# A change to a kernel

A Trainium2 kernel in raw Bass. Each change is traced through the code before it is run; then its result is given, and at the end why.

## The inputs

From the reference program:

~~~python
D_MODEL = 1024
BATCH = 1
SEQ = 128
DEPTH = 2
DEC_BATCH = 1
DEC_SEQ = 1024
PAST_LEN = 128
GRID_W = 64
HEAD_DIM = 64
N_EVEN = (DEPTH + 1) // 2
N_ODD = DEPTH // 2
Q_BLOCK = 128
A_HEADS = D_MODEL // 128
A_KV_HEADS = A_HEADS // 4
A_WINDOW = 128
A_BLOCK = 128
ROPE_BASE = 10000.0
HY_CH = D_MODEL // 2
HY_ORDER = 2
HY_SHORT = 3
HY_EMB = 33
HY_FILT_W = 64
HY_FAST_DECAY = 0.3
HY_SLOW_DECAY = 1.5
HY_DECAY_TARGET = 1e-2
HY_SHIFT = 0.05
C_HEADS = D_MODEL // 128
C_SHORT = 3
C_CHUNK = 64
D_HEADS = D_MODEL // 128
NA_KH_MAX = 8
NA_KW = 16
N_EXPERTS = 16
EC_CAPACITY = 2
MOE_D_FF = D_MODEL
EPS = 1e-6
NEG_INF = -1e30
A_Q_W = A_HEADS * HEAD_DIM
A_KV_W = A_KV_HEADS * HEAD_DIM
EVEN_IN = A_Q_W + 2 * A_KV_W + 3 * HY_CH
EVEN_MIX = A_Q_W + HY_CH
C_W = C_HEADS * HEAD_DIM
D_W = D_HEADS * HEAD_DIM
ODD_IN = 4 * C_W + 4 * C_HEADS + 3 * D_W
ODD_MIX = C_W + D_W
kernel_name = 'hybrid_diffusion_trunk_step'
~~~

The reference program's inputs, by name, type and shape:

~~~text
x_prompt: float32 [1, 128, 1024]
x_sample: float32 [1, 1024, 1024]
cache_attn_k: float32 [1, 1, 128, 2, 64]
cache_attn_v: float32 [1, 1, 128, 2, 64]
state_delta: float32 [1, 1, 2, 8, 64, 64]
cache_na_k: float32 [1, 1, 128, 8, 64]
cache_na_v: float32 [1, 1, 128, 8, 64]
c: float32 [1, 1024]
c_ctx: float32 [1024]
w_ada: float32 [2, 1024, 6144]
b_ada: float32 [2, 6144]
norm_mix: float32 [2, 1024]
norm_ffn: float32 [2, 1024]
norm_final: float32 [1024]
even_w_in: float32 [1, 1024, 2304]
even_w_out: float32 [1, 1024, 1024]
attn_sink: float32 [1, 8]
hy_conv_w: float32 [1, 3, 1536]
hy_conv_b: float32 [1, 1536]
hy_w1: float32 [1, 33, 64]
hy_b1: float32 [1, 64]
hy_w2: float32 [1, 64, 64]
hy_b2: float32 [1, 64]
hy_w3: float32 [1, 64, 2048]
hy_freq: float32 [1, 64]
hy_skip: float32 [1, 2, 512]
odd_w_in: float32 [1, 1024, 3616]
odd_w_out: float32 [1, 1024, 1024]
gdn_conv_w: float32 [1, 3, 1536]
gdn_a_log: float32 [1, 2, 8]
gdn_dt_bias: float32 [1, 2, 8]
gdn_norm: float32 [1, 64]
na_rpb: float32 [1, 8, 15, 31]
moe_router: float32 [2, 1024, 16]
moe_w_gate: float32 [2, 16, 1024, 1024]
moe_w_up: float32 [2, 16, 1024, 1024]
moe_w_down: float32 [2, 16, 1024, 1024]
~~~

## The kernel

This version passes the check below. Parts that the changes do not touch are left out, as marked.

~~~python
import math
from contextlib import ExitStack
import numpy as np
import concourse.bass as bass
from concourse import mybir
F32 = mybir.dt.float32
U32 = mybir.dt.uint32
F32R = mybir.dt.float32r
ALU = mybir.AluOpType
ACT = mybir.ActivationFunctionType
AX = mybir.AxisListType
P = 128
D = 1024
KD = D // P
TS = 1024
TP = 128
T = TS + TP
NT = T // P
NTS = TS // P
HD = 64
BANK = 512
EPS = 1e-6
NEG = -1e30
GRID_W = 64
MIX = 512
CONV = 3 * MIX
CC = CONV // P
# ... lines 28 to 30 left out
E = 16
CAP_S = 2 * TS // E
CAP_P = 2 * TP // E
SLOTS = CAP_S + CAP_P
class Link:
    def __init__(self, eng, sem, base=0):
        self.eng, self.sem, self.base, self.n = eng, sem, base, 0
# ... lines 38 to 59 left out
    def sb(self, name, shape, dt=F32):
        return self.ctx.enter_context(self.nc.sbuf_tensor(f"{self.name}_{name}", shape, dt))
    def ps(self, name, shape, dt=F32):
        return self.ctx.enter_context(self.nc.psum_tensor(f"{self.name}_{name}", shape, dt))
    def sem(self, name):
        self.sems.append(self.ctx.enter_context(self.nc.semaphore(f"{self.name}_{name}")))
        return self.sems[-1]
# ... lines 67 to 73 left out
def all_rows(ap, rows=P):
# ... lines 75 to 84 left out
        at = base + per_cond * c
# ... lines 86 to 89 left out
    def __init__(self, s, nc, keep, l, n, x, hT, make_hT=True):
        self.nc, self.keep, self.l, self.n, self.x, self.hT = nc, keep, l, n, x, hT
        self.sq = s.sb("sq", [P, D])
        self.ss = s.sb("ss", [P, NT])
        self.rstd = s.sb("rstd", [P, NT])
        self.eps = s.sb("eps", [P, 1])
        self.banks = [s.ps(f"turn{i}", [P, BANK]) for i in range(2)]
        self.ready = s.sem("x_ready")
        self.eps_set = s.sem("eps_set")
        self.squared = s.sem("squared")
        self.rooted = s.sem("rooted")
        self.scaled = s.sem("xn_done")
        self.rec = s.sem("rstd_done")
        self.turned = s.sem("turned")
        self.taken = s.sem("hT_done")
    def scalar(self, act, wait_x):
        nc = self.nc
        for at, width, _ in token_groups():
# ... lines 108 to 121 left out
        at, width, _ = token_groups()[group]
# ... lines 123 to 130 left out
        for at, width, _ in token_groups():
# ... lines 132 to 142 left out
        for at, width, c in token_groups()[groups]:
# ... lines 144 to 150 left out
def load_x(sp, io, x, sems, source, only=None):
    for t in range(NT) if only is None else [only]:
        src = source["x"][t * P:(t + 1) * P, :] if "x" in source else (
            source["xs"][t * P:(t + 1) * P, :] if t < NTS else source["xp"])
        sp.dma_start(x[:, t, :], src).then_inc(sems[t], 16)
def three_passes(nc, out, lhs, rhs, ks, first=True, last=True):
    passes = [(k, a, b) for k in ks for a, b in ((0, 0), (0, 1), (1, 0))]
    for n, (k, a, b) in enumerate(passes):
        mm = nc.tensor.matmul(out, lhs(a, k), rhs(b, k), start=first and n == 0, stop=last and n == len(passes) - 1)
# ... lines 160 to 162 left out
def project(nc, io, keep, l, spare=None):
# ... lines 164 to 168 left out
    TG = T // 3
# ... lines 170 to 195 left out
        squares = hT_low[:, :, (NT - 1) * P:]
        ss = s.sb("ss", [P, NT])
        rstd = s.sb("rstd", [P, NT])
        eps = s.sb("eps", [P, 1])
        turn_bank = [s.ps(f"turn{i}", [P, BANK]) for i in range(2)]
        eps_set, squared, rooted, recip, scaled, turned, taken = (
            s.sem(n) for n in ("eps_set", "squared", "rooted", "recip", "scaled", "turned", "taken"))
# ... lines 203 to 457 left out
def attention(nc, io, keep, l, spare=None):
# ... lines 459 to 462 left out
    with Stage(nc, f"attn{l}") as s:
        tok = s.sb("tok", [P, NT, tmw])
        QT = s.sb("QT", [P, 4, T])
        KT = s.sb("KT", [P, nkc, T])
        CKT = s.sb("CKT", [P, nkc, P])
        ck = None if even else s.sb("ck", [P, kw])
        cv = s.sb("cv", [P, kw])
        SB = 8 if even else 2
# ... lines 471 to 482 left out
def attention_units(nc, io, keep, plan, m):
    l, even, W, groups, pairs = plan.l, plan.even, plan.W, plan.groups, plan.pairs
    units = [u for pair in pairs for u in pair]
    tok, QT, KT, CKT, ck, cv, sink, sc_sb, SB, nkc, kw, tmw = (m[x] for x in ("tok", "QT", "KT", "CKT", "ck", "cv", "sink", "sc_sb", "SB", "nkc", "kw", "tmw"))
# ... lines 487 to 497 left out
    with Stage(nc, f"attnrun{l}") as s:
# ... lines 499 to 521 left out
        roped, chain, k_turned, q_turned, k_taken, q_taken = (s.sem(n) for n in ("roped", "rope_step", "k_turned", "q_turned", "k_taken", "q_taken"))
        sink_set, zeros_set, mid_edge, mid_set, trig_in = (s.sem(n) for n in ("sink_set", "zeros_set", "mid_edge", "mid_set", "trig_in"))
        MW = BANK // 2
# ... lines 525 to 929 left out
        rows = s.sb("rows", [2, FIRST])
# ... lines 931 to 951 left out
        at = 2 * NTS * 512
# ... lines 953 to 958 left out
        bk = [s.ps(f"b{i}", [P, BANK]) for i in range(2)]
# ... lines 960 to 962 left out
        cond_in, small_in, ident_in, silu_done = s.sem("cond_in"), s.sem("small_in"), s.sem("ident_in"), s.sem("silu_done")
        row_done, rows_out, flat_in = s.sem("row_done"), s.sem("rows_out"), s.sem("flat_in")
        row_mm, turned, gain_done = s.sem("row_mm"), s.sem("turned"), s.sem("gain_done")
# ... lines 966 to 1209 left out
        self.at = (0, TS)[i]
        self.half = self.L // 2
        self.rows = min(self.half, P)
# ... lines 1213 to 1235 left out
        conv = s.sb("conv", [P, TS])
# ... lines 1237 to 1244 left out
        folded, turned, turn_taken, dft_done, prod_done, y_done, inv_done, odd_done, conv_done, u_done = (
            s.sem(n) for n in ("folded", "turned", "turn_taken", "dft_done", "prod_done", "y_done", "inv_done", "odd_done", "conv_step", "u_done"))
# ... lines 1247 to 1505 left out
CUT_ROOM = 8
# ... lines 1507 to 1528 left out
    def fetch(self, nc, io, keep, e):
        nc.gpsimd.indirect_dma_start(out=self.xg[e % 2][:], out_offset=None, in_=io["xn"],
                                     in_offset=bass.IndirectOffsetOnAxis(ap=keep.slot_s[:, e:e + 1], axis=0)).then_inc(self.xg_in[e % 2], 16)
# ... lines 1532 to 1535 left out
def mix_out(nc, io, keep, l, wall, split, tokens):
    w = io["even_w_out" if l == 0 else "odd_w_out"][0].rearrange("(k p) n -> p k n", p=P)
    with Stage(nc, f"out{l}") as s:
# ... lines 1539 to 1553 left out
        ss = s.sb("ss", [P, NT])
        rstd = s.sb("rstd", [P, NT])
        eps = s.sb("eps", [P, 1])
# ... lines 1557 to 1560 left out
        LATE = 32
# ... lines 1562 to 1568 left out
        top = s.sb("top", [E, SLOTS])
        idxf = s.sb("idxf", [E, SLOTS])
        acc = [s.ps(f"acc{i}", [P, 2, BANK]) for i in range(2)]
        turn_bank = [s.ps(f"turn{i}", [P, BANK]) for i in range(2)]
        rt = [s.ps(f"rt{i}", [P, BANK]) for i in range(2)]
# ... lines 1574 to 1576 left out
        gate_in, wr_in, cleared, parts_set, shift_done = (s.sem(n) for n in ("gate_in", "wr_in", "cleared", "parts_set", "shift_done"))
        acc_done, gated, x_done = s.sem("acc_done"), s.sem("gated"), s.sem("x_done")
        squared, rooted, recip, xn_done = (s.sem(n) for n in ("squared", "rooted", "recip", "xn_done"))
        turned, taken, taken_last = s.sem("turned"), s.sem("taken"), s.sem("taken_last")
# ... lines 1581 to 1584 left out
        top_step, top_done, topp_done, slots_turned, slotsp_turned, slots_set, slotsp_set = (
# ... lines 1586 to 1593 left out
        def _(sp):
# ... lines 1595 to 1598 left out
            def load_x_ring(t):
# ... lines 1600 to 1603 left out
                src = io["x_of"][l]
# ... lines 1605 to 1649 left out
        def _(pe):
# ... lines 1651 to 1738 left out
            shares_back(2)
            pe.wait_ge(topp_done, 1)
# ... lines 1741 to 1746 stand in the diff
                    pe.wait_ge(taken, 2 * NTS)
                else:
                    pe.wait_ge(xp_set, n - 1)
                for i in range(2):
                    for g in range(E // PG):
# ... lines 1752 to 1761 stand in the diff
                act.wait_ge(mix_in[t % RAW], 16 * (t // RAW + 1))
                if t >= 2:
                    act.wait_ge(acc_done, t - 1)
                nc.scalar.activation(split.mix[0][t % 2][:], split.mix_raw[t % RAW][:], ACT.Copy).then_inc(mix_up, 1)
            def take_turned(t):
                for f in range(2):
                    act.wait_ge(turned, 2 * t + f + 1)
                    nc.scalar.activation(xT[:, 4 * f:4 * f + 4, t * P:(t + 1) * P], turn_bank[f][:].rearrange("p (k t) -> p k t", t=P), ACT.Copy).then_inc(taken, 1)
            def root(t):
                act.wait_ge(x_done, t + 1)
                if t == 0:
                    act.wait_ge(cleared, 1)
# ... lines 1774 to 1816 left out
            for n in range(4):
                act.wait_ge(xp_turned, n + 1)
                for i in range(2):
                    k = 2 * n + i
                    ins = nc.scalar.activation(tokens.xpT[:, k].rearrange("p g c -> p (g c)"), turn_bank[n % 2][:, 2 * i * P:(2 * i + 2) * P], ACT.Identity,
                                               bias=co[:, 1, k:k + 1], scale=co[:, 0, k:k + 1])
                ins.then_inc(xp_set, 1)
        @blk.gpsimd
        def _(pool):
# ... lines 1826 to 1837 left out
            for g in range(E // PG):
# ... lines 1839 to 1846 stand in the diff
            def add_tile(t):
# ... lines 1848 to 1854 left out
            def reciprocal(t):
                dve.wait_ge(rooted, t + 1)
                nc.vector.reciprocal(rstd[:, t:t + 1], rstd[:, t:t + 1]).then_inc(recip, 1)
# ... lines 1858 to 1871 left out
            def take_shares(g):
                dst = (aff[0:E, :], aff[LATE:LATE + E, :], affp[:])[g]
# ... lines 1874 to 1892 left out
            for c in range(2):
                co = keep.coef[:, l, 1, c]
                nc.vector.tensor_tensor(w_mod[:, c], wr[:], co[:, 0, :].unsqueeze(2).broadcast_to([P, KD, E]), ALU.mult)
                ins = nc.vector.tensor_tensor(shift_part[:, :, c, :], wr[:], co[:, 1, :].unsqueeze(2).broadcast_to([P, KD, E]), ALU.mult)
# ... lines 1897 to 1945 left out
def experts(nc, io, keep, l, wall, tokens):
# ... lines 1947 to 1953 left out
    with Stage(nc, f"moe{l}") as s:
# ... lines 1955 to 1961 left out
        sgp = s.sb("sgp", [P, BANK])
# ... lines 1963 to 1969 left out
        small_bank, turn_bank = s.ps("small", [P, BANK]), s.ps("turn", [P, BANK])
# ... lines 1971 to 1976 left out
        ys_done, yp_done, row_in, cleared = s.sem("ys_done"), s.sem("yp_done"), s.sem("row_in"), s.sem("cleared")
        blk = s.block()
        NF = 2
        def turned(k, e=1):
            return (Y[:, 0, :] if e == 0 and k >= 4 else turn_bank)[:, (k % 4) * P:(k % 4 + 1) * P]
        @blk.sync
        def _(sp):
            sp.dma_start(rowg[:], all_rows(io["mrow"][l, 0, 5 * D:6 * D])).then_inc(row_in, 16)
            for q in range(4):
                src = io["mrow"][l, 1, 5 * D + 256 * q:5 * D + 256 * (q + 1)]
                sp.dma_start(rowgp[32 * q:32 * (q + 1), :], all_rows(src, 32)).then_inc(row_in, 16)
            for n, chunk in enumerate(order):
# ... lines 1989 to 1992 left out
        def _(pool):
            def fetch(e):
                tokens.fetch(nc, io, keep, e)
            def add_back(e):
# ... lines 1997 to 2002 stand in the diff
            for e in range(E):
                if e + 4 < E:
                    pool.wait_ge(x_turned, NF * (e + 3))
                    fetch(e + 4)
# ... lines 2007 to 2011 left out
        def _(pe):
# ... lines 2013 to 2031 left out
            def turn_hp(e):
                pe.wait_ge(hp_done, e + 1)
                pe.wait_ge(hT_cut, 2 * e + 2)
                for f in range(4):
                    mm = nc.tensor.transpose(turn_bank[:, f * 64:f * 64 + 48], hp[64:112, f * P:(f + 1) * P], keep.ident[64:112, 64:112])
                mm.then_inc(hp_turned, 1)
            def big(bank, stat, e, m, k):
                n = place[e, m, k]
                pe.wait_ge(w_cut, n + 1)
                cut = (w_high[n % CUT_ROOM], w_low[n % CUT_ROOM])
                for i, (a, b) in enumerate(((0, 0), (0, 1), (1, 0))):
                    for half in range(2):
                        mm = nc.tensor.matmul(bank[:, half, :], stat[a][:, k, :], cut[b][:, half * BANK:(half + 1) * BANK],
# ... lines 2045 to 2050 stand in the diff
                    pe.wait_ge(hpT_done, e + 1)
                    pe.wait_ge(hp_done, min(e + 2, E))
                    if e == E - 1:
                        pe.wait_ge(yp_done, E - 1)
                for k in ks:
                    for q in range(4):
                        if down:
                            n = place[e, "d", k]
                            out, stat, w = small_bank[32 * q:32 * q + CAP_P, 0:256], hpT[:, k // 4, k % 4, :], raw_rows(wall, n)[:, 256 * q:256 * q + 256]
                        else:
                            n = place[e, "gu"[q // 2], k]
                            out, stat, w = small_bank[32 * q:32 * q + CAP_P, :], xpT[:, k, e // PG, CAP_P * (e % PG):CAP_P * (e % PG + 1)], raw_rows(wall, n)[:, BANK * (q % 2):BANK * (q % 2 + 1)]
                        nc.tensor.matmul(out, stat, w, start=k == 0, stop=k == KD - 1, tile_position=(0, 32 * q)).then_inc(small_done, 1)
            def down(e):
# ... lines 2065 to 2069 left out
                    if k == 5:
                        small_rows(e, range(0, 4), True)
# ... lines 2072 to 2078 stand in the diff
                    pe.wait_ge(h_done, e)
                for k in range(KD):
# ... lines 2081 to 2100 left out
        def _(act):
            def silu(e):
                act.wait_ge(big_done, place[e, "u", KD - 1] + 1)
                if e:
                    act.wait_ge(h_done, e)
                nc.scalar.activation(sg[:], G[:].rearrange("p a n -> p (a n)"), ACT.Silu).then_inc(sg_done, 1)
                act.wait_ge(small_done, 4 * (small[e, "u", KD - 1] + 1))
                if e:
                    act.wait_ge(hp_done, e)
                nc.scalar.activation(sgp[64:64 + CAP_P, :], small_bank[0:CAP_P, :], ACT.Silu)
                nc.scalar.activation(sgp[96:96 + CAP_P, :], small_bank[32:32 + CAP_P, :], ACT.Silu).then_inc(sgp_done, 1)
            def round_h(e, half):
                act.wait_ge(h_turned, 2 * e + half + 1)
                nc.scalar.activation(hT_high[:, 4 * half:4 * half + 4, :], turn_bank[:].rearrange("p (f t) -> p f t", f=4), ACT.Copy).then_inc(hT_up, 1)
            def take_hp(e):
                act.wait_ge(hp_turned, e + 1)
                src = turn_bank[:, 0:256].rearrange("p (f a c) -> p a f c", f=4, a=2)[:, :, :, 0:CAP_P]
                nc.scalar.activation(hpT[:], src, ACT.Copy).then_inc(hpT_done, 1)
            def round_tokens(e):
                act.wait_ge(x_set, NF * (e + 1))
                nc.scalar.activation(xT_high[e % 2][:], xT[:], ACT.Copy).then_inc(x_up, 1)
# ... lines 2122 to 2136 stand in the diff
                    silu(0)
                if m == "g" and e and k in (2, 3):
# ... lines 2139 to 2150 left out
        def _(dve):
            def set_tokens(e, i):
                dve.wait_ge(x_turned, NF * e + i + 1)
                if e and i == 0:
                    dve.wait_ge(x_cut, e + 1)
                co = keep.coef[:, l, 1, 0]
                for k in range(4 * i, 4 * i + 4):
                    ins = nc.vector.tensor_scalar(xT[:, k, :], turned(k, e), co[:, 0, k:k + 1], co[:, 1, k:k + 1], ALU.mult, ALU.add)
                ins.then_inc(x_set, 1)
# ... lines 2160 to 2162 left out
            def cut_first(i):
                dve.wait_ge(x_up, i + 1)
                part = slice(4 * i, 4 * i + 4)
                nc.vector.tensor_tensor(xT_low[0][:, part], xT[:, part], xT_high[0][:, part].bitcast(F32), ALU.subtract).then_inc(x_cut, 1)
# ... lines 2167 to 2179 left out
            def results(e):
# ... lines 2181 to 2185 left out
                for q in range(4):
                    rows = slice(32 * q, 32 * q + CAP_P)
                    ins = nc.vector.scalar_tensor_tensor(yp[e % 2][:, 256 * q:256 * q + 256], small_bank[rows, 0:256], keep.gate_p[rows, e:e + 1],
                                                         rowgp[rows, :], ALU.mult, ALU.mult)
                ins.then_inc(yp_done, 1)
# ... lines 2191 to 2205 stand in the diff
                    multiply(0)
                if m == "g" and e >= 2 and k == 2:
# ... lines 2208 to 2210 left out
                if m == "g" and e + 1 < E and k == 6:
                    set_tokens(e + 1, 0)
                if (e, m, k) == (1, "g", 0):
                    set_tokens(1, 1)
# ... lines 2215 to 2225 left out
def mix_and_experts(nc, io, keep, l):
    with Stage(nc, f"ffn{l}") as s:
        tokens = Tokens(s)
# ... lines 2229 to 2233 left out
def final_norm(nc, io, keep):
    with Stage(nc, "final") as s:
        x = s.sb("x", [P, NT, D])
        sq = s.sb("sq", [P, D])
        ss = s.sb("ss", [P, NT])
        rstd = s.sb("rstd", [P, NT])
        eps = s.sb("eps", [P, 1])
        gain = s.sb("gain", [P, D])
        x_in = [s.sem(f"x_in{t}") for t in range(NT)]
        gain_in, eps_set, squared, rooted, recip, y_done, y_out = (
# ... lines 2244 to 2246 left out
        def _(sp):
# ... lines 2248 to 2251 left out
            for t in range(NT):
                sp.wait_ge(y_done, t + 1)
                dst = io["y_sample"][0, t * P:(t + 1) * P, :] if t < NTS else io["y_prompt"][0]
# ... lines 2255 to 2275 left out
HEADS = 8
HALF = P // 2
BASE = 16
NB = P // BASE
LEVELS = 3
ROWS = NT * 2 * HEADS
def delta_net(nc, io, keep):
    with Stage(nc, "gdn") as s:
        m = {}
        m["kv"] = s.sb("kv", [P, NT, 2, MIX])
        m["QT"] = s.sb("QT", [P, 4, T])
        m["KT"] = s.sb("KT", [P, 4, T])
        for n in ("beta", "g", "gc", "egc"):
            m[n] = s.sb(n, [P, NT, 2, HEADS])
        m["incl"] = s.sb("incl", [P, 2, P])
        m["joins"] = s.sb("joins", [P, LEVELS, 2, HALF])
        m["own"] = s.sb("own", [P, NB])
# ... lines 2293 to 2295 left out
        m["o"] = s.sb("o", [P, NT, MIX])
        delta_chunks(nc, io, keep, m)
# ... lines 2298 to 2307 stand in the diff
        dt_bias = s.sb("dt_bias", [P, 2, HEADS])
# ... lines 2309 to 2321 stand in the diff
            sp.dma_start(ab[:].rearrange("p t a h -> p t (a h)"), io["tm"][1][:, MIX:MIX + 32].rearrange("(t p) a -> p t a", p=P)).then_inc(ab_in, 16)
# ... lines 2323 to 2330 stand in the diff
            for d in range(2):
                for r in range(2):
                    sp.dma_start(S[64 * r:64 * r + 64, d, :, 64 * r:64 * r + 64],
                                 io["state_delta"][0, 0, d, r:8:2].rearrange("h k v -> k h v")).then_inc(s_in, 16)
            sp.wait_ge(s_in, 96)
# ... lines 2336 to 2369 stand in the diff
            act.wait_ge(gate_dve, 1)
            nc.scalar.activation(soft[:], x[:], ACT.Abs).then_inc(gate_act, 1)
            act.wait_ge(gate_act, 2)
            nc.scalar.activation(soft[:], soft[:], ACT.Exp, scale=-1.0).then_inc(gate_act, 1)
            nc.scalar.activation(a_log[:], a_log[:], ACT.Exp).then_inc(gate_act, 1)
# ... lines 2375 to 2403 stand in the diff
            nc.vector.tensor_tensor(x[:], ab[:, :, 0:2, :], rows(dt_bias), ALU.add).then_inc(gate_dve, 1)
            dve.wait_ge(gate_act, 3)
            nc.vector.tensor_scalar(soft[:], soft[:], 1.0, None, ALU.add).then_inc(gate_dve, 1)
            dve.wait_ge(gate_act, 5)
            nc.vector.scalar_tensor_tensor(x[:].rearrange("p t d h -> p (t d h)"), x[:].rearrange("p t d h -> p (t d h)"), 0.0,
                                           soft[:].rearrange("p t d h -> p (t d h)"), ALU.max, ALU.add).then_inc(gate_dve, 1)
# ... lines 2410 to 2421 stand in the diff
            nc.vector.reciprocal(ss[:], ss[:]).then_inc(recip, 1)
            dve.wait_ge(recip, 1)
# ... lines 2424 to 2442 stand in the diff
        bb = s.sb("bb", [P, NT, BASE])
        E_ = s.sb("E", [P, NT, BASE, BASE])
        M = s.sb("M", [P, NT, BASE, BASE])
        X = s.sb("X", [P, NT, BASE, BASE])
        Y = s.sb("Y", [P, NT, BASE, BASE])
        prod = s.sb("prod", [P, NT * BASE * BASE])
        pk = [s.ps(f"pk{i}", [P, HEADS, P]) for i in range(2)]
# ... lines 2450 to 2462 stand in the diff
        def _(sp):
            for i, name in enumerate(("gcT", "betaT")):
                sp.wait_ge(row_taken, i + 1)
                sp.dma_start(io[name][0:P, :], rows[:, i, :]).then_inc(row_out, 16)
                sp.dma_start(io[name][P:ROWS, :], rest[:, i, :]).then_inc(row_out, 16)
            sp.wait_ge(row_out, 64)
# ... lines 2469 to 2482 stand in the diff
            sp.wait_ge(inv_done, 1)
            for w, parts in enumerate(((X, Y), (Y, X))):
# ... lines 2485 to 2492 stand in the diff
        def _(pe):
            for i, src in enumerate((gc, beta)):
                flat = src[:].rearrange("p t d h -> p (t d h)")
                nc.tensor.transpose(pk[i][:, 0, :], flat[:, 0:P], keep.ident[:])
                nc.tensor.transpose(pk[i][0:ROWS - P, 4, :], flat[:, P:ROWS], keep.ident[:]).then_inc(row_turned, 1)
            for t in range(NT):
                at = slice(t * P, (t + 1) * P)
                for bank, src, done, taken in ((pk, KT, kk_mm, kk_taken), (pq, QT, qk_mm, qk_taken)):
                    if bank is pk and t < 2:
                        pe.wait_ge(row_taken, t + 1)
                    if t >= 2:
                        pe.wait_ge(taken, t - 1)
                    for h in range(HEADS):
                        r = slice(64 * (h % 2), 64 * (h % 2) + 64)
                        mm = nc.tensor.matmul(bank[t % 2][:, 4 * (h % 2) + h // 2, :], KT[r, h // 2, at], src[r, h // 2, at], start=True, stop=True)
                    mm.then_inc(done, 1)
        @blk.scalar
        def _(act):
            for i in range(2):
                act.wait_ge(row_turned, i + 1)
# ... lines 2513 to 2526 stand in the diff
                    nc.scalar.activation(E_[:], E_[:], ACT.Exp, scale=-1.0).then_inc(E_step, 1)
        @blk.gpsimd
        def _(pool):
# ... lines 2530 to 2532 left out
            nc.gpsimd.tensor_copy(Y[:].rearrange("p t i c -> p t (i c)")[:, :, 0:BASE * BASE:BASE + 1], bb[:]).then_inc(Y_set, 1)
# ... lines 2534 to 2548 stand in the diff
                                            gcb[:].unsqueeze(2).broadcast_to([P, NT, BASE, BASE]), ALU.subtract).then_inc(E_done, 1)
# ... lines 2550 to 2555 left out
            nc.vector.tensor_tensor(M[:], M[:], bb[:].unsqueeze(3).broadcast_to([P, NT, BASE, BASE]), ALU.mult).then_inc(M_step, 1)
# ... lines 2557 to 2564 left out
def delta_chunks(nc, io, keep, m):
    kv, QT, KT, gc, egc, incl, joins, own, S, o = (m[x] for x in ("kv", "QT", "KT", "gc", "egc", "incl", "joins", "own", "S", "o"))
# ... lines 2567 to 2571 left out
    with Stage(nc, "gdnc") as s:
        HW = [P, HEADS, P]
        E_ = [s.sb(f"E{i}", HW) for i in range(2)]
# ... lines 2575 to 2579 left out
        TT = [s.sb(f"TT{i}", HW) for i in range(3)]
        W = s.sb("W", [P, HEADS, HALF])
# ... lines 2582 to 2590 left out
        bs = s.ps("s", [P, BANK])
        bk = s.ps("k", [P, BANK])
        bq = s.ps("q", [P, BANK])
# ... lines 2594 to 2853 left out
        sq = s.sb("sq", [P, 2, MIX])
        ss = s.sb("ss", [P, NT, HEADS])
        w = s.sb("w", [P, HD])
        eps = s.sb("eps", [P, 1])
        oT = s.sb("oT", [P, 2, 4, P])
        bt = [s.ps(f"t{i}", [P, BANK]) for i in range(2)]
        zg_in, w_in, silu_done, squared, summed, eps_set, rooted, recip, step, o_done, turned, taken = (
            s.sem(n) for n in ("zg_in", "w_in", "silu_done", "squared", "summed", "eps_set", "rooted", "recip", "step", "o_done", "turned", "taken"))
# ... lines 2862 to 2918 left out
        self.ident = s.sb("ident", [P, P])
        self.coef = s.sb("coef", [P, 2, 2, 2, 2, KD])
        self.silu = s.sb("silu", [P, KD, 2])
# ... lines 2922 to 2950 left out
    none, before, after = np.zeros((P, P), f), np.where(j >= i, f(0), f(NEG)), np.where(j <= i, f(0), f(NEG))
# ... lines 2952 to 3001 left out
    return out | {"ident": np.eye(P, dtype=f), "band": band, "cos": by_tile(np.cos(angle)), "sin": by_tile(np.sin(angle)),
            "colmask": colmask}
# ... lines 3004 to 3007 left out
        io[n] = [scratch[n + "0"], scratch[n + "1"]]
    for n in ("rpbpad", "spec", "kk", "qk", "gcT", "betaT", "diag", "inv"):
        io[n] = scratch[n]
# ... lines 3011 to 3014 left out
        keep = Keep(s)
# ... lines 3016 to 3032 left out
    arrays, io, scratch, outs = {}, {}, {}, {}
# ... lines 3034 to 3036 left out
        io[name] = nc.dram_tensor(name, a.shape, F32, kind="ExternalInput").ap()
# ... lines 3038 to 3045 left out
~~~

## The check

Each version is built for the chip and then run in the instruction-level simulator with its race detector on. The run must end, and the outputs must be finite and agree with the reference within bounds. A version can fail by a data race, a semaphore race, a deadlock, NaN or inf, wrong values, a read of memory that it has not written, or a refusal by the build. The simulator fills memory that was never written with NaN and refuses most reads of bytes that still belong to an earlier tile.

## Change 1, to the kernel above

~~~diff
--- before.py
+++ after.py
@@ -1741,6 +1741,10 @@
             for n, src in enumerate((idxf, top)):
                 mm = nc.tensor.transpose(rt[1][0:CAP_P, 3 * P + n * E:3 * P + (n + 1) * E], src[:, CAP_S:SLOTS], keep.ident[0:E, 0:E])
             mm.then_inc(slotsp_turned, 1)
+            pe.wait_ge(top_done, 1)
+            for n, src in enumerate((idxf, top)):
+                mm = nc.tensor.transpose(rt[0][:, n * E:(n + 1) * E], src[:, 0:CAP_S], keep.ident[0:E, 0:E])
+            mm.then_inc(slots_turned, 1)
             pe.wait_ge(xgp_in, 16 * (E // PG))
             for n in range(4):
                 if n < 2:
@@ -1752,10 +1756,6 @@
                         k = 2 * n + i
                         mm = nc.tensor.transpose(turn_bank[n % 2][:, (2 * i + g) * P:(2 * i + g + 1) * P], xgp[g][:, k * P:(k + 1) * P], keep.ident[:])
                 mm.then_inc(xp_turned, 1)
-            pe.wait_ge(top_done, 1)
-            for n, src in enumerate((idxf, top)):
-                mm = nc.tensor.transpose(rt[0][:, n * E:(n + 1) * E], src[:, 0:CAP_S], keep.ident[0:E, 0:E])
-            mm.then_inc(slots_turned, 1)
         @blk.scalar
         def _(act):
             def round_mix(t):
@@ -1839,8 +1839,7 @@
                 nc.gpsimd.indirect_dma_start(out=xgp[g][:], out_offset=None, in_=io["xn"],
                                              in_offset=bass.IndirectOffsetOnAxis(ap=rows_p[:, g:g + 1], axis=0)).then_inc(xgp_in, 16)
             pool.wait_ge(slots_set, 1)
-            for e in range(2):
-                tokens.fetch(nc, io, keep, e)
+            tokens.fetch(nc, io, keep, 0)
         @blk.vector
         def _(dve):
             link, step = Link(dve, soft), Link(dve, top_step)
@@ -1997,6 +1996,7 @@
                 for src, rows in ((ys, keep.slot_s[:, e:e + 1]), (yp, keep.slot_p[0:CAP_P, e:e + 1])):
                     nc.gpsimd.indirect_dma_start(out=io["x"][l], out_offset=bass.IndirectOffsetOnAxis(ap=rows, axis=0),
                                                  in_=src[e % 2][:], in_offset=None, compute_op=ALU.add).then_inc(added, 16)
+            fetch(1)
             for e in range(2, 4):
                 pool.wait_ge(x_turned, NF * (e - 1))
                 fetch(e)
@@ -2045,6 +2045,8 @@
                                               start=k == 0 and i == 0, stop=k == KD - 1 and i == 2)
                 mm.then_inc(big_done, 1)
             def small_rows(e, ks, down):
+                if not down and ks[0] == 0 and e == 0:
+                    pe.wait_ge(cleared, 1)
                 if not down and ks[0] == 0 and e >= 2:
                     pe.wait_ge(yp_done, e - 1)
                 if down and ks[0] == 0:
@@ -2072,7 +2074,6 @@
                 small_rows(e, range(4, KD), True)
             for i in range(NF):
                 turn_tokens(0, i)
-            pe.wait_ge(cleared, 1)
             for e in range(E):
                 pe.wait_ge(x_cut, e + 2 if e else 1)
                 if e:
@@ -2122,15 +2123,14 @@
             def round_first(i):
                 act.wait_ge(x_set, i + 1)
                 nc.scalar.activation(xT_high[0][:, 4 * i:4 * i + 4], xT[:, 4 * i:4 * i + 4], ACT.Copy).then_inc(x_up, 1)
-            act.wait_ge(cleared, 1)
             for n, (e, m, k) in enumerate(order):
                 if n >= RAW_ROOM:
                     act.wait_ge(w_in[n % RAW_ROOM], 16 * (n // RAW_ROOM))
                 if n >= CUT_ROOM:
                     act.wait_ge(big_done, n - CUT_ROOM + 1)
                 nc.scalar.activation(w_high[n % CUT_ROOM][:], raw_rows(wall, n), ACT.Copy).then_inc(w_up, 1)
-                if n in (2, 3):
-                    round_first(n - 2)
+                if n in (1, 2):
+                    round_first(n - 1)
                 if m == "d" and k == 4 and e + 1 < E:
                     silu(e + 1)
                 if (e, m, k) == (1, "u", 1):
@@ -2191,15 +2191,16 @@
                 dve.wait_ge(big_done, place[e, "d", KD - 1] + 1)
                 nc.vector.scalar_tensor_tensor(ys[e % 2][:], Y[:].rearrange("p a n -> p (a n)"), keep.gate_s[:, e:e + 1], rowg[:],
                                                ALU.mult, ALU.mult).then_inc(ys_done, 1)
-            nc.vector.memset(small_bank[:], 0.0)
-            nc.vector.memset(sgp[:], 0.0).then_inc(cleared, 1)
             for n, (e, m, k) in enumerate(order):
+                if n == 3:
+                    nc.vector.memset(small_bank[:], 0.0)
+                    nc.vector.memset(sgp[:], 0.0).then_inc(cleared, 1)
                 dve.wait_ge(w_up, n + 1)
                 nc.vector.tensor_tensor(w_low[n % CUT_ROOM][:], raw_rows(wall, n), w_high[n % CUT_ROOM][:].bitcast(F32), ALU.subtract).then_inc(w_cut, 1)
-                if n == 2:
-                    for i in range(NF):
-                        set_tokens(0, i)
-                        cut_first(i)
+                if n < NF:
+                    set_tokens(0, n)
+                if 1 <= n <= NF:
+                    cut_first(n - 1)
                 if m == "d" and k == 4 and e + 1 < E:
                     multiply(e + 1)
                 if (e, m, k) == (1, "u", 1):
@@ -2298,10 +2299,14 @@
         delta_outputs(nc, io, keep, m)
 def delta_prepare(nc, io, keep, m):
     kv, QT, KT, beta, g, gc, egc, incl, S = (m[x] for x in ("kv", "QT", "KT", "beta", "g", "gc", "egc", "incl", "S"))
+    ORDER = [4, 5, 6, 7, 0, 1, 2, 3, 8, 9, 10, 11]
+    NORMED = 8
+    ROOM = 4
     with Stage(nc, "gdnp") as s:
         zc = s.sb("zc", [P, CC, T])
         q = s.sb("q", [P, NT, MIX])
-        sq = s.sb("sq", [P, 2, MIX])
+        squares = [s.sb(f"squares{i}", [P, T]) for i in range(ROOM)]
+        pair = s.sb("pair", [P, 2])
         ss = s.sb("ss", [P, NT, 2, HEADS])
         ab = s.sb("ab", [P, NT, 4, HEADS])
         a_log = s.sb("a_log", [P, 2, HEADS])
@@ -2309,13 +2314,16 @@
         x = s.sb("x", [P, NT, 2, HEADS])
         soft = s.sb("soft", [P, NT, 2, HEADS])
         eps = s.sb("eps", [P, 1])
-        bq, bkk, bv = ([s.ps(f"{n}{i}", [P, BANK]) for i in range(2)] for n in ("bq", "bk", "bv"))
+        there, bv = ([s.ps(f"{n}{i}", [P, BANK]) for i in range(2)] for n in ("there", "bv"))
+        back_q, back_k = s.ps("back_q", [P, BANK]), s.ps("back_k", [P, BANK])
+        bs = s.ps("bs", [P, NT, 2, HEADS])
         bg = s.ps("bg", [P, 2, NT * HEADS])
-        z_in = [s.sem(f"z_in{c}") for c in range(CC)]
+        z_in = [s.sem(f"z_in{i}") for i in range(CC)]
         ab_in, small_in, s_in, s_zero = s.sem("ab_in"), s.sem("small_in"), s.sem("s_in"), s.sem("s_zero")
-        silu_done, turned, q_taken, v_taken, squared, summed = (s.sem(n) for n in ("silu_done", "turned", "q_taken", "v_taken", "squared", "summed"))
-        rooted, recip, scaled, back, back_taken = (s.sem(n) for n in ("rooted", "recip", "scaled", "back", "back_taken"))
-        gate_act, gate_dve, g_mm, eps_set = s.sem("gate_act"), s.sem("gate_dve"), s.sem("g_mm"), s.sem("eps_set")
+        silu_done, squared, summed, pair_set = (s.sem(n) for n in ("silu_done", "squared", "summed", "pair_set"))
+        rooted, recip, turned, scaled, v_turned, v_taken = (s.sem(n) for n in ("rooted", "recip", "turned", "scaled", "v_turned", "v_taken"))
+        back, back_taken = s.sem("back"), s.sem("back_taken")
+        gate_act, gate_dve, g_mm = s.sem("gate_act"), s.sem("gate_dve"), s.sem("g_mm")
         blk = s.block()
         @blk.sync
         def _(sp):
@@ -2323,8 +2331,8 @@
             sp.dma_start(incl[:], io["incl"].rearrange("d p i -> p d i")).then_inc(small_in, 16)
             sp.dma_start(a_log[:].rearrange("p d h -> p (d h)"), all_rows(io["gdn_a_log"][0].rearrange("d h -> (d h)"))).then_inc(small_in, 16)
             sp.dma_start(dt_bias[:].rearrange("p d h -> p (d h)"), all_rows(io["gdn_dt_bias"][0].rearrange("d h -> (d h)"))).then_inc(small_in, 16)
-            for c in range(CC):
-                sp.dma_start(zc[:, c, :], io["conv"][1][c * P:(c + 1) * P, :]).then_inc(z_in[c], 16)
+            for i, c in enumerate(ORDER):
+                sp.dma_start(zc[:, c, :], io["conv"][1][c * P:(c + 1) * P, :]).then_inc(z_in[i], 16)
             sp.dma_start(m["joins"][:], io["joins"].rearrange("s d p i -> p s d i")).then_inc(s_in, 16)
             sp.dma_start(m["own"][:], io["own"]).then_inc(s_in, 16)
             sp.wait_ge(s_zero, 1)
@@ -2336,34 +2344,50 @@
         @blk.gpsimd
         def _(pool):
             nc.gpsimd.memset(S[:], 0.0).then_inc(s_zero, 1)
-            nc.gpsimd.memset(eps[:], EPS).then_inc(eps_set, 1)
         @blk.tensor
         def _(pe):
+            def turn_back(t):
+                pe.wait_ge(scaled, 2 * (t + 1))
+                if t:
+                    pe.wait_ge(back_taken, 2 * t)
+                for bank, rows in ((back_q, q[:, t, :]), (back_k, kv[:, t, 0, :])):
+                    for j in range(4):
+                        mm = nc.tensor.transpose(bank[:, j * P:(j + 1) * P], rows[:, j * P:(j + 1) * P], keep.ident[:])
+                mm.then_inc(back, 1)
+            pe.wait_ge(pair_set, 1)
+            for i, c in enumerate(ORDER[:NORMED]):
+                if i == 4:
+                    pe.wait_ge(gate_dve, 4)
+                    for d in range(2):
+                        mm = nc.tensor.matmul(bg[:, d, :], incl[:, d, :], g[:, :, d, :], start=True, stop=True)
+                    mm.then_inc(g_mm, 1)
+                pe.wait_ge(squared, i + 1)
+                of, j = divmod(c, 4)
+                for t in range(NT):
+                    mm = nc.tensor.matmul(bs[:, t, of, 2 * j:2 * j + 2], squares[i % ROOM][:, t * P:(t + 1) * P], pair[:], start=True, stop=True)
+                mm.then_inc(summed, 1)
+            for t in range(NT):
+                for of in (1, 0):
+                    if t:
+                        pe.wait_ge(scaled, 2 * t - of)
+                    for j in range(4):
+                        mm = nc.tensor.transpose(there[of][:, j * P:(j + 1) * P], zc[:, 4 * of + j, t * P:(t + 1) * P], keep.ident[:])
+                    mm.then_inc(turned, 1)
+                if t:
+                    turn_back(t - 1)
+            turn_back(NT - 1)
             pe.wait_ge(silu_done, CC)
             for t in range(NT):
                 if t >= 2:
-                    pe.wait_ge(q_taken, 2 * (t - 1))
                     pe.wait_ge(v_taken, t - 1)
-                for n, bank in enumerate((bq, bkk, bv)):
-                    for j in range(4):
-                        mm = nc.tensor.transpose(bank[t % 2][:, j * P:(j + 1) * P], zc[:, 4 * n + j, t * P:(t + 1) * P], keep.ident[:])
-                mm.then_inc(turned, 1)
-            pe.wait_ge(gate_dve, 4)
-            for d in range(2):
-                mm = nc.tensor.matmul(bg[:, d, :], incl[:, d, :], g[:, :, d, :], start=True, stop=True)
-            mm.then_inc(g_mm, 1)
-            for t in range(NT):
-                if t >= 2:
-                    pe.wait_ge(back_taken, 2 * (t - 1))
-                elif t == 0:
-                    pe.wait_ge(q_taken, 2 * NT)
-                pe.wait_ge(scaled, 2 * (t + 1))
-                for n, (bank, src) in enumerate(((bq, q[:, t, :]), (bkk, kv[:, t, 0, :]))):
-                    for j in range(4):
-                        mm = nc.tensor.transpose(bank[t % 2][:, j * P:(j + 1) * P], src[:, j * P:(j + 1) * P], keep.ident[:])
-                mm.then_inc(back, 1)
+                for j in range(4):
+                    mm = nc.tensor.transpose(bv[t % 2][:, j * P:(j + 1) * P], zc[:, 8 + j, t * P:(t + 1) * P], keep.ident[:])
+                mm.then_inc(v_turned, 1)
         @blk.scalar
         def _(act):
+            def silu(i):
+                act.wait_ge(z_in[i], 16)
+                nc.scalar.activation(zc[:, ORDER[i], :], zc[:, ORDER[i], :], ACT.Silu).then_inc(silu_done, 1)
             act.wait_ge(ab_in, 16)
             act.wait_ge(small_in, 48)
             nc.scalar.activation(beta[:], ab[:, :, 2:4, :], ACT.Sigmoid).then_inc(gate_act, 1)
@@ -2375,29 +2399,31 @@
             act.wait_ge(gate_act, 4)
             act.wait_ge(gate_dve, 2)
             nc.scalar.activation(soft[:], soft[:], ACT.Ln).then_inc(gate_act, 1)
-            for c in range(CC):
-                act.wait_ge(z_in[c], 16)
-                nc.scalar.activation(zc[:, c, :], zc[:, c, :], ACT.Silu).then_inc(silu_done, 1)
-            for t in range(NT):
-                act.wait_ge(turned, t + 1)
-                nc.scalar.activation(kv[:, t, 1, :], bv[t % 2][:], ACT.Copy).then_inc(v_taken, 1)
-                act.wait_ge(q_taken, 2 * (t + 1))
-                if t:
-                    act.wait_ge(summed, t)
-                nc.scalar.activation(sq[:, 0, :], q[:, t, :], ACT.Square)
-                nc.scalar.activation(sq[:, 1, :], kv[:, t, 0, :], ACT.Square).then_inc(squared, 1)
+            for i in range(NORMED):
+                silu(i)
+                act.wait_ge(silu_done, i + 1)
+                if i >= ROOM:
+                    act.wait_ge(summed, i - ROOM + 1)
+                nc.scalar.activation(squares[i % ROOM][:], zc[:, ORDER[i], :], ACT.Square).then_inc(squared, 1)
+            act.wait_ge(summed, NORMED)
+            act.wait_ge(pair_set, 1)
+            nc.scalar.activation(ss[:], bs[:], ACT.Sqrt, bias=eps[:]).then_inc(rooted, 1)
+            for i in range(NORMED, CC):
+                silu(i)
             act.wait_ge(gate_dve, 5)
             nc.scalar.activation(egc[:], gc[:], ACT.Exp).then_inc(gate_act, 1)
-            act.wait_ge(summed, NT)
-            act.wait_ge(eps_set, 1)
-            nc.scalar.activation(ss[:], ss[:], ACT.Sqrt, bias=eps[:]).then_inc(rooted, 1)
             for t in range(NT):
                 act.wait_ge(back, t + 1)
                 at = slice(t * P, (t + 1) * P)
-                nc.scalar.activation(QT[:, :, at], bq[t % 2][:].rearrange("p (j t) -> p j t", j=4), ACT.Copy).then_inc(back_taken, 1)
-                nc.scalar.activation(KT[:, :, at], bkk[t % 2][:].rearrange("p (j t) -> p j t", j=4), ACT.Copy).then_inc(back_taken, 1)
+                nc.scalar.activation(QT[:, :, at], back_q[:].rearrange("p (j t) -> p j t", j=4), ACT.Copy).then_inc(back_taken, 1)
+                nc.scalar.activation(KT[:, :, at], back_k[:].rearrange("p (j t) -> p j t", j=4), ACT.Copy).then_inc(back_taken, 1)
         @blk.vector
         def _(dve):
+            nc.vector.memset(eps[:], EPS)
+            for r in range(2):
+                nc.vector.memset(pair[64 * r:64 * r + 64, r:r + 1], 1.0)
+                ins = nc.vector.memset(pair[64 * r:64 * r + 64, 1 - r:2 - r], 0.0)
+            ins.then_inc(pair_set, 1)
             dve.wait_ge(ab_in, 16)
             dve.wait_ge(small_in, 48)
             rows = lambda a: a[:].unsqueeze(1).broadcast_to([P, NT, 2, HEADS])
@@ -2410,12 +2436,6 @@
             dve.wait_ge(gate_dve, 3)
             nc.vector.scalar_tensor_tensor(g[:].rearrange("p t d h -> p t (d h)"), x[:].rearrange("p t d h -> p t (d h)"), -1.0,
                                            a_log[:].rearrange("p d h -> p (d h)").unsqueeze(1).broadcast_to([P, NT, 16]), ALU.mult, ALU.mult).then_inc(gate_dve, 1)
-            for t in range(NT):
-                dve.wait_ge(turned, t + 1)
-                nc.vector.tensor_copy(q[:, t, :], bq[t % 2][:]).then_inc(q_taken, 1)
-                nc.vector.tensor_copy(kv[:, t, 0, :], bkk[t % 2][:]).then_inc(q_taken, 1)
-                dve.wait_ge(squared, t + 1)
-                nc.vector.tensor_reduce(ss[:, t].rearrange("p a h -> p (a h)"), sq[:].rearrange("p a (h d) -> p (a h) d", d=HD), axis=AX.X, op=ALU.add).then_inc(summed, 1)
             dve.wait_ge(g_mm, 1)
             nc.vector.tensor_copy(gc[:].rearrange("p t d h -> p d t h"), bg[:].rearrange("p d (t h) -> p d t h", h=HEADS)).then_inc(gate_dve, 1)
             dve.wait_ge(rooted, 1)
@@ -2424,19 +2444,18 @@
             nc.vector.tensor_scalar(ss[:, :, 0, :], ss[:, :, 0, :], HD ** -0.5, None, ALU.mult).then_inc(recip, 1)
             dve.wait_ge(recip, 2)
             for t in range(NT):
-                for a, y in ((0, q[:, t, :]), (1, kv[:, t, 0, :])):
-                    y = y.rearrange("p (h d) -> p h d", d=HD)
-                    nc.vector.tensor_tensor(y, y, ss[:, t, a, :].unsqueeze(2).broadcast_to([P, HEADS, HD]), ALU.mult).then_inc(scaled, 1)
-def own_block(a, own):
-    return (a.rearrange("p h (b c) -> p h b c", c=BASE),
-            own.rearrange("p (o b u) -> p o b u", o=1, u=1).broadcast_to([P, HEADS, NB, BASE]))
+                for of, y in ((1, kv[:, t, 0, :]), (0, q[:, t, :])):
+                    dve.wait_ge(turned, 2 * t + 2 - of)
+                    nc.vector.tensor_tensor(y.rearrange("p (h d) -> p h d", d=HD), there[of][:].rearrange("p (h d) -> p h d", d=HD),
+                                            ss[:, t, of, :].unsqueeze(2).broadcast_to([P, HEADS, HD]), ALU.mult).then_inc(scaled, 1)
+            for t in range(NT):
+                dve.wait_ge(v_turned, t + 1)
+                nc.vector.tensor_copy(kv[:, t, 1, :], bv[t % 2][:]).then_inc(v_taken, 1)
 def delta_blocks(nc, io, keep, m):
     QT, KT, gc, beta, own = (m[x] for x in ("QT", "KT", "gc", "beta", "own"))
     with Stage(nc, "gdna") as s:
-        kk = [s.sb(f"kk{i}", [P, HEADS, P]) for i in range(2)]
+        kk = s.sb("kk", [P, NT, HEADS, P])
         qk = [s.sb(f"qk{i}", [P, HEADS, P]) for i in range(2)]
-        cut = s.sb("cut", [P, HEADS, P])
-        diag = [s.sb(f"diag{i}", [P, HEADS, BASE]) for i in range(2)]
         rows = s.sb("rows", [P, 2, P])
         rest = s.sb("rest", [ROWS - P, 2, P])
         gcb = s.sb("gcb", [P, NT, BASE])
@@ -2450,13 +2469,13 @@
         pq = [s.ps(f"pq{i}", [P, HEADS, P]) for i in range(2)]
         row_turned, row_taken, row_out = s.sem("row_turned"), s.sem("row_taken"), s.sem("row_out")
         kk_mm, qk_mm, kk_taken, qk_taken = s.sem("kk_mm"), s.sem("qk_mm"), s.sem("kk_taken"), s.sem("qk_taken")
-        cut_done, diag_done = s.sem("cut_done"), s.sem("diag_done")
-        kk_out, qk_out, diag_out = ([s.sem(f"{n}{i}") for i in range(2)] for n in ("kk_out", "qk_out", "diag_out"))
+        kk_out, diag_out = s.sem("kk_out"), s.sem("diag_out")
+        qk_out = [s.sem(f"qk_out{i}") for i in range(2)]
         gcb_in, bb_in, M_in = s.sem("gcb_in"), s.sem("bb_in"), s.sem("M_in")
         E_done, E_step, Y_set, M_step, solve, inv_out = (s.sem(n) for n in ("E_done", "E_step", "Y_set", "M_step", "solve", "inv_out"))
         inv_done = s.sem("inv_done")
         blk = s.block()
-        by_head = lambda a: a[:].rearrange("p (j r) i -> p r j i", r=2)
+        by_head = lambda a: (a[:] if a is qk[0] or a is qk[1] else a).rearrange("p (j r) i -> p r j i", r=2)
         by_bank = lambda a: a[:].rearrange("p (r j) i -> p r j i", r=2)
         half = P // 2
         @blk.sync
@@ -2469,14 +2488,14 @@
             for dst, name, done in ((gcb, "gcT", gcb_in), (bb, "betaT", bb_in)):
                 sp.dma_start(dst[:], io[name].rearrange("(t r) (b i) -> (r b) t i", t=NT, i=BASE)).then_inc(done, 16)
             for t in range(NT):
-                sp.wait_ge(diag_done, t + 1)
-                sp.dma_start(io["diag"][t].rearrange("h p c -> p h c"), diag[t % 2][:]).then_inc(diag_out[t % 2], 16)
                 sp.wait_ge(kk_taken, t + 1)
-                sp.dma_start(io["kk"][t], kk[t % 2][:]).then_inc(kk_out[t % 2], 16)
+                for b in range(NB):
+                    of_block = slice(b * BASE, (b + 1) * BASE)
+                    sp.dma_start(io["diag"][t, :, of_block, :].rearrange("h p c -> p h c"), kk[of_block, t, :, of_block]).then_inc(diag_out, 16)
+                sp.dma_start(io["kk"][t], kk[:, t]).then_inc(kk_out, 16)
                 sp.wait_ge(qk_taken, t + 1)
                 sp.dma_start(io["qk"][t], qk[t % 2][:]).then_inc(qk_out[t % 2], 16)
-            for i in range(2):
-                sp.wait_ge(diag_out[i], 16 * len(range(i, NT, 2)))
+            sp.wait_ge(diag_out, 16 * NB * NT)
             for d in range(2):
                 sp.dma_start(M[half * d:half * d + half].rearrange("p t i c -> p t (i c)"),
                              io["diag"].rearrange("t h (b i) c -> (h b) t (i c)", i=BASE)).then_inc(M_in, 16)
@@ -2485,8 +2504,8 @@
                 for d in range(2):
                     sp.dma_start(io["inv"][w].rearrange("(t d h) (b i) c -> d (h b) t (i c)", t=NT, d=2, i=BASE)[d],
                                  parts[d][half * d:half * d + half].rearrange("p t i c -> p t (i c)")).then_inc(inv_out, 16)
+            sp.wait_ge(kk_out, 16 * NT)
             for i in range(2):
-                sp.wait_ge(kk_out[i], 16 * len(range(i, NT, 2)))
                 sp.wait_ge(qk_out[i], 16 * len(range(i, NT, 2)))
             sp.wait_ge(inv_out, 64)
         @blk.tensor
@@ -2513,14 +2532,9 @@
                 nc.scalar.activation(rows[:, i, :], pk[i][:, 0, :], ACT.Copy)
                 nc.scalar.activation(rest[:, i, :], pk[i][0:ROWS - P, 4, :], ACT.Copy).then_inc(row_taken, 1)
             for t in range(NT):
-                for dst, bank, mm, out, taken in ((kk, pk, kk_mm, kk_out, kk_taken), (qk, pq, qk_mm, qk_out, qk_taken)):
-                    act.wait_ge(mm, t + 1)
-                    if t >= 2:
-                        act.wait_ge(out[t % 2], 16 * (t // 2))
-                        if dst is kk:
-                            act.wait_ge(cut_done, t - 1)
-                    nc.scalar.activation(by_head(dst[t % 2]), by_bank(bank[t % 2]), ACT.Copy).then_inc(taken, 1)
-                if t == 3:
+                act.wait_ge(kk_mm, t + 1)
+                nc.scalar.activation(by_head(kk[:, t]), by_bank(pk[t % 2]), ACT.Copy).then_inc(kk_taken, 1)
+                if t == 4:
                     act.wait_ge(E_done, 1)
                     nc.scalar.activation(E_[:], E_[:], ACT.Abs).then_inc(E_step, 1)
                     act.wait_ge(E_step, 1)
@@ -2534,15 +2548,10 @@
         @blk.vector
         def _(dve):
             for t in range(NT):
-                dve.wait_ge(kk_taken, t + 1)
-                if t:
-                    dve.wait_ge(diag_done, t)
-                a, mask = own_block(kk[t % 2][:], own[:])
-                nc.vector.tensor_tensor(cut[:].rearrange("p h (b c) -> p h b c", c=BASE), a, mask, ALU.mult).then_inc(cut_done, 1)
-                dve.wait_ge(cut_done, t + 1)
+                dve.wait_ge(qk_mm, t + 1)
                 if t >= 2:
-                    dve.wait_ge(diag_out[t % 2], 16 * (t // 2))
-                nc.vector.tensor_reduce(diag[t % 2][:], cut[:].rearrange("p h (b c) -> p h c b", c=BASE), axis=AX.X, op=ALU.add).then_inc(diag_done, 1)
+                    dve.wait_ge(qk_out[t % 2], 16 * (t // 2))
+                nc.vector.tensor_copy(by_head(qk[t % 2]), by_bank(pq[t % 2])).then_inc(qk_taken, 1)
                 if t == 2:
                     dve.wait_ge(gcb_in, 16)
                     nc.vector.tensor_tensor(E_[:], gcb[:].unsqueeze(3).broadcast_to([P, NT, BASE, BASE]),
~~~

### Trace

1. Hunks in diff order.
- mix_out PE: the `rt[0]` transposes and `slots_turned` move ahead of the `xgp_in` wait.
- mix_out Pool: only `fetch(0)` remains.
- experts Pool: `fetch(1)` is issued first.
- experts PE: the `cleared` wait moves into `small_rows`.
- experts ACT: the `cleared` wait goes, and `round_first` runs at n = 1, 2.
- experts DVE: the memsets move to n == 3, with `set_tokens`/`cut_first` spread over n = 0..2.
- delta_prepare: new chunk order, `squares`, `pair`, banks `there`, `back_q`, `back_k`, `bs`; sums come from matmul; DVE scales straight from PSUM.
- `own_block` is deleted.
- delta_blocks: `kk` holds all tiles, `cut`/`diag` go, the diagonal is cut by DMA, and qk evacuation moves from ACT to DVE.

2. mix_out PE. Could `pe.wait_ge(top_done, 1)` block what DVE needs to reach `top_done`? PE has already passed `topp_done` and posted `slotsp_turned`. The work now behind the wait is `xp_turned`, whose printed consumer is ACT. `top_done` concerns `idxf`/`top`, filled by DVE; its exact lines are left out. The printed PE work still to come feeds the prompt tokens, not the top-k. No cycle shows.

3. `fetch(1)` writes `xg[1]` and adds 16 to `xg_in[1]`. `keep.slot_s` was ordered for Pool by `slots_set` in the earlier stage. The next user of `xg[1]` is `fetch(3)`, behind `x_turned >= NF * 2 = 4`, so token set 1 has been turned by then. `fetch(2)` waits for 2 and uses `xg[0]`. Any mix_out wait on `xg_in[1]` would be in lines left out.

4. experts start, by hand.
- PE turns both halves of tokens 0: `x_turned` = 2.
- ACT n=0 rounds w0. DVE n=0: `w_up` 1, `w_cut` 1, `set_tokens(0,0)`, so `x_set` 1.
- ACT n=1: w1, then `round_first(0)` waits `x_set` 1 and gives `x_up` 1.
- DVE n=1: `set_tokens(0,1)` gives `x_set` 2 before `cut_first(0)` waits `x_up` 1.
- ACT n=2: `round_first(1)` waits `x_set` 2 and gives `x_up` 2. DVE n=2: `cut_first(1)`.
- DVE n=3: memsets, `cleared` 1.

No step needs `big_done`, which ACT first asks for at n = 8. PE stopping at `cleared` in `small_rows(0, ...)` cannot stop DVE from reaching n=3. There is no cycle.

5. Who else touches `small_bank` or `sgp` before the memsets? For e = 0, `turned` uses `turn_bank` and `Y[:, 0, :]`, not `small_bank`. The first small matmul follows the new wait in PE order. ACT writes `sgp` in `silu(0)` only after `small_done` reaches its count, and those matmuls follow `cleared`; the removed ACT wait is covered through PE. The increment sits on the second memset, and VectorE is strict FIFO, so it covers the first. The chunk order inside the unprinted calls is not visible, but `start=k == 0` makes 0 the natural first chunk.

6. delta_prepare, sums. `pair` is 1 on partitions 0–63 of column 0 and 64–127 of column 1, 0 elsewhere; all four pieces are written before `pair_set`. For c = 4, `divmod` gives of = 1, j = 0: `bs[:, t, 1, 0:2]` is the [128 tokens, 2] product of `squares` with `pair`. That is the sum over 64 channels for heads 0 and 1. For c = 3 it is q, heads 6 and 7. Over eight chunks and nine tiles all 144 columns are written. `start=True` on each clears bits and not data, and nothing accumulates, so earlier columns survive.

7. Ring `squares`. ACT i=4 waits `summed` 1 and i=7 waits `summed` 4; PE posts `summed` i+1 after the nine matmuls. PE at i=4 waits `gate_dve` 4, which needs `gate_act` 5; ACT issues all five gate activations before its loop. So there is no cycle. Square waits `silu_done >= i + 1`, the same-engine read after write. `eps` comes before the memset that carries `pair_set`, and ACT waits on `pair_set` before Sqrt.

8. Turns and scaling.
- t=0: PE fills `there[1]` (`turned` 1) and `there[0]` (2); DVE waits 1 for k and 2 for q.
- t=1: PE waits `scaled` 1 before refilling `there[1]` and 2 before `there[0]`, matching the DVE order k, q.
- `turn_back(0)` waits `scaled` 2; `turn_back(1)` waits `scaled` 4 and `back_taken` 2.
- Last: `turn_back(8)` waits `scaled` 18 and `back_taken` 16.

ACT gets there after `gate_dve` 5, which DVE posts before it waits `rooted`, and ACT posts `rooted` before that wait. The zc reads are covered by `squared`, eight of them already waited for. Each multiply has one PSUM input plus `ss` in SBUF: legal. `ss` is finished behind `recip` 2.

9. V: PE waits `silu_done` 12, and t=2 waits `v_taken` 1 before reusing `bv[0]`. DVE copies after its scaling loop, which does not depend on V. Sound.

10. PSUM room: 2 + 2 + 2 + `bs` + `bg` is eight tensors, at most 8 banks. Do `bs` and `bg` (576 bytes each) share a bank? If so, DVE's copy of `bg` after `g_mm` could meet PE writing `bs` for i = 4..7, a collision by the Trainium skill's PSUM page. How `psum_tensor` places small tensors is not printed, so this stays open as a risk.

11. SBUF: prepare holds zc 55296, q 18432, squares 18432 and under 4 KiB more. Blocks holds kk 36864, qk 8192, the four 9216-byte solve arrays, prod 9216 and small ones, near 94 KB. Beside roughly 87 KB of shared tiles, both come to about 182 KB. `Keep` is partly unprinted, so the total cannot be formed, but the visible margin is wide.

12. delta_blocks diagonal. The DMA for b = 3 takes `kk[48:64, t, :, 48:64]` into `diag[t, :, 48:64, :]` as (p, h, c). The old mask-and-sum kept exactly those columns, so the values match. Partition stepping is through dim 0 only. `diag_out` totals 16 * 8 * 9, waited in full before M is loaded; partial mixing of increments is never relied on. `kk_out` is waited at 144 at the end.

13. qk on DVE: t=2 waits `qk_out[0]` 16, which SP issues after `qk_taken` 1. PE t=2 waits `qk_taken` 1 and `kk_taken` 1. ACT at t=4 waits `E_done`, posted by DVE in its t=2 trip, which needs `qk_mm` 3 and `gcb_in`; neither waits on ACT's t=4 trip. `by_head(kk[:, t])` receives an access pattern, while qk goes through `a[:]`. Banks `pk` and `pq` are separate, so ACT and DVE do not meet in one.

14. Deleted names: `sq`, `q_taken`, `eps_set`, `cut_done`, `diag_done` have no printed use left. `own_block` has none either; the delta_chunks body is left out.

15. Forecast. No printed line gives a race, a cycle or a wrong value. The riskiest new access is PE refilling the single `there[of]` bank each tile, closed by `pe.wait_ge(scaled, 2 * t - of)`. What remains is the placement of `bs` beside `bg` and the unprinted lines. The version is expected to pass.

Verdict before the run: it passes the check (chance of passing: 78 in 100).

### Result

The version passed the check. It also gave the right result on a Trainium2 chip.

## Why change 1 passed

A near version failed with a data race:

~~~text
RaceCondition: Serialization hazard (Pool instruction with Q7 core 4 writing SBUF partitions 64-79 then Pool instruction with Q7 core 0 writing SBUF partitions 64-79): the earlier instruction is Pool instruction #269 and engine Pool is only synchronized with Pool instructions through #268 when the current instruction issues; two Q7 cores both reading, or both writing, the same 16 SBUF partitions at the same time can corrupt data and hang the Pool engine (seen on trn2 hardware). Make the Pool engine wait for the earlier instruction's completion before it issues the current one.
Earlier instruction:
[cut]
~~~

From that version to this one:

~~~diff
--- before.py
+++ after.py
@@ -2344,9 +2344,4 @@
         @blk.gpsimd
         def _(pool):
-            nc.gpsimd.memset(eps[:], EPS)
-            for r in range(2):
-                nc.gpsimd.memset(pair[64 * r:64 * r + 64, r:r + 1], 1.0)
-                ins = nc.gpsimd.memset(pair[64 * r:64 * r + 64, 1 - r:2 - r], 0.0)
-            ins.then_inc(pair_set, 1)
             nc.gpsimd.memset(S[:], 0.0).then_inc(s_zero, 1)
         @blk.tensor
@@ -2425,4 +2420,9 @@
         @blk.vector
         def _(dve):
+            nc.vector.memset(eps[:], EPS)
+            for r in range(2):
+                nc.vector.memset(pair[64 * r:64 * r + 64, r:r + 1], 1.0)
+                ins = nc.vector.memset(pair[64 * r:64 * r + 64, 1 - r:2 - r], 0.0)
+            ins.then_inc(pair_set, 1)
             dve.wait_ge(ab_in, 16)
             dve.wait_ge(small_in, 48)
@@ -2479,5 +2479,4 @@
         by_bank = lambda a: a[:].rearrange("p (r j) i -> p r j i", r=2)
         half = P // 2
-        DG = 1
         @blk.sync
         def _(sp):
@@ -2491,10 +2490,7 @@
             for t in range(NT):
                 sp.wait_ge(kk_taken, t + 1)
-                if t % DG == DG - 1:
-                    some = slice(t - DG + 1, t + 1)
-                    for b in range(NB):
-                        rows_b = slice(b * BASE, (b + 1) * BASE)
-                        for u in range(t - DG + 1, t + 1):
-                            sp.dma_start(io["diag"][u, :, rows_b, :].rearrange("h p c -> p h c"), kk[rows_b, u, :, rows_b]).then_inc(diag_out, 16)
+                for b in range(NB):
+                    of_block = slice(b * BASE, (b + 1) * BASE)
+                    sp.dma_start(io["diag"][t, :, of_block, :].rearrange("h p c -> p h c"), kk[of_block, t, :, of_block]).then_inc(diag_out, 16)
                 sp.dma_start(io["kk"][t], kk[:, t]).then_inc(kk_out, 16)
                 sp.wait_ge(qk_taken, t + 1)
~~~

The place most easily broken is the setup of `eps` and `pair` in `delta_prepare`. The two halves of `pair` start at partitions 0 and 64, so the four memsets work on different partition ranges.

In the near version they ran on Pool, with only `ins.then_inc(pair_set, 1)` on the last and no Pool wait between them. The message names core 4 writing partitions 64-79 and then core 0 writing partitions 64-79. Q7 cores are counted from the operand's start partition: a 128-partition memset reaches 64-79 with core 4, while one starting at 64 reaches them with core 0. Among the lines that differ, the pair that runs core 4 and then core 0 there is `nc.gpsimd.memset(eps[:], EPS)` followed by the first memset at `64 * r` with r = 1; the message does not name the tiles, and a later pair, the half memset and `memset(S[:], 0.0)`, would run core 0 then core 4.

Here those memsets stand under `_(dve)`, VectorE having no Q7 cores, and Pool in this stage keeps one memset, of `S`. `pe.wait_ge(pair_set, 1)` and `act.wait_ge(pair_set, 1)` still guard the readers.

The trace in hindsight. The forecast was right. Steps 6 and 7 checked that `pair` and `eps` are written before `pair_set` and that ACT waits on it, but never asked why the fills stand on VectorE, so the core hazard went unseen.

Step 11's itemised numbers for blocks sum to 91136, and `rows` and `rest` add 1024 each with `gcb` and `bb` 576 each, giving 94336; that is 94 KB, so the sum stands. 

Step 10's doubt is settled for the check and the one chip run: no collision of `bs` and `bg` appeared. Steps 2, 3 and 5 rested partly on left-out lines.

To carry over. When small fills move to or from Pool, compare the start partitions of neighbouring Pool instructions: if different Q7 cores reach the same 16 partitions, Pool needs a wait between them.
